# A change to a kernel

A Trainium2 kernel in raw Bass. Each change is traced through the code before it is run; then its result is given, and at the end why.

## The inputs

From the reference program:

~~~python
D_MODEL = 1024
BATCH = 1
SEQ = 512
DEPTH = 1
N_META = 16
D_MIX = 2 * D_MODEL
D_SSD = D_MIX // 2
SSD_HEAD_DIM = 64
SSD_HEADS = D_SSD // SSD_HEAD_DIM
SSD_GROUPS = 2
SSD_HEADS_PER_GROUP = SSD_HEADS // SSD_GROUPS
SSD_STATE = 128
SSD_CONV = 4
SSD_CHUNK = 256
D_XBC = D_SSD + 2 * SSD_GROUPS * SSD_STATE
D_S5 = D_MIX - D_SSD
S5_GROUP_WIDTH = 16
S5_GROUPS = D_S5 // S5_GROUP_WIDTH
S5_STATE = 64
D_FF = 4 * D_MODEL
D_IN_PROJ = D_SSD + D_XBC + SSD_HEADS + D_S5
NORM_EPS = 1e-5
DT_MIN = 0.001
DT_MAX = 0.1
_first_inputs = first_inputs
_narrow_inputs = first_inputs
DEPTH_2 = 2
CTX_LEN = 256
GRID_W = 64
CONV_DIM = 512
CONV_K = 31
NA_HEADS = 8
HEAD_DIM = 64
NA_DIM = NA_HEADS * HEAD_DIM
NA_KH_MAX = 8
NA_KW = 16
ROPE_THETA = 10000.0
FFN_DIM = 2816
FFN_CONV_K = 3
N_BRANCH = 2
EPS = 1e-6
GLU_END = 2 * CONV_DIM
QKV_END = GLU_END + 3 * NA_DIM
IN_DIM = QKV_END + N_BRANCH * D_MODEL
_drawn_inputs = setup_inputs
def setup_inputs(seed=0):
    out = dict(first_inputs(seed))
    for name, value in second_inputs(seed + 1).items():
        if name != "x":
            out[name + "_2"] = value
    return out
def setup_inputs(seed=0):
    import zlib
    import numpy as np
    out = dict(_drawn_inputs(seed))
    spreads = {}
    factors = {'lam_re': 6.675,
     'ctx_2': 2.748,
     'norm1_g_2': 8.0,
     'conv_dw_b_2': 8.0,
     'conv_ln_g_2': 8.0,
     'conv_ln_b_2': 8.0,
     'na_rpb_2': 8.0,
     'norm2_g_2': 6.392,
     'ffn_dw_b_2': 6.896,
     'final_norm_g_2': 2.837}
    for name, (base, spread) in spreads.items():
        noise = np.random.default_rng([zlib.crc32(name.encode()), seed]).standard_normal(out[name].shape)
        drawn = base * np.exp(spread * noise) if base else spread * noise
        out[name] = jnp.asarray(drawn.astype(out[name].dtype))
    for name, factor in factors.items():
        out[name] = (out[name] * factor).astype(out[name].dtype)
    return out
~~~

## The kernel

This version passes the check below. Parts that the changes do not touch are left out, as marked.

~~~python
import math
import numpy as np
import concourse.bass as bass
import concourse.mybir as mybir
from concourse.alu_op_type import AluOpType as ALU
F32 = mybir.dt.float32
F32R = mybir.dt.float32r
ACT = mybir.ActivationFunctionType
AX = mybir.AxisListType
P = 128
DM = 1024
NT = DM // P
SEQ, N_META = 512, 16
TM = SEQ + N_META
# ... lines 15 to 21 left out
LB = 8
NB = TM // LB
# ... lines 24 to 32 left out
GW, GH = 64, 8
# ... lines 34 to 36 left out
R = 4
# ... lines 38 to 42 left out
U_ADA = U_GLU + R
# ... lines 44 to 49 left out
    at = 0
# ... lines 51 to 60 left out
CONST = {"ident": 0, "ones": 128, "ones512": 256, "tri": 384, "rot": 512, "cos": 640, "sin": 1152, "keep": 1664}
NCONST = 1664 + NCH * CHUNK
class Steps:
    def __init__(self, sem, names, first=0):
        self.sem, self.names, self.n = sem, names, len(names)
        self.first, self.taken = first, 0
    def part(self, passes):
# ... lines 68 to 72 left out
    def past(self, step, i=0, back=0):
        return (i + (self.first + CREDIT - back)) * self.n + self.names.index(step) + 1
def build(nc, A, out):
    base, K = 16640, 1024
    def at(name, shape, offset, dt=F32):
        assert base + offset + int(np.prod(shape[1:])) * 4 <= 229368, name
        return nc.alloc_sbuf_tensor_at(name, shape, dt, offset=base + offset, align_bytes=4)
    def sem(name):
        return nc.alloc_semaphore(name)
    def steps(name, *names):
        s = Steps(sem(name), names)
        every_steps.append(s)
        return s
    every_steps = []
    wraw = at("wraw", [P, R, 8, P], 0)
    whi = at("whi", [P, R, 8, P], 16 * K, F32R)
    wlo = at("wlo", [P, R, 8, P], 32 * K, F32R)
    O_H, O_HC, O_X = 48 * K, 64 * K, 72 * K
    res = at("res", [P, NT, SEQ], O_H)
    resc = at("resc", [P, NT, CTX], O_HC)
# ... lines 93 to 103 left out
    O_M = O_V + NVEC * 4
    mod = at("mod", [P, 2, 48, 2], O_M)
    cs = at("cs", [P, 8, 2], O_M + 768)
    gm = at("gm", [P, 2, 2, 8, 2], O_M + 832)
    O_KC = O_M + 832 + 256
    kctx = at("kctx", [P, 4, CTX], O_KC)
    vctx = at("vctx", [P, 2, CONV], O_KC + 4 * K)
    SC = O_KC + 8 * K
    ps = nc.alloc_psum_tensor("ps", [P, 8, 512], F32)
    ident = cst[:, CONST["ident"]:CONST["ident"] + P]
# ... lines 114 to 120 left out
    def col(name, k=0):
        return vec[:, bass.ds(VEC[name][0] + k, 1)]
# ... lines 123 to 126 left out
    lo_done = [sem(f"w_lo{s}") for s in range(R)]
# ... lines 128 to 132 left out
    def slot(g, i=0, rb=0):
        return g % R, g // R + i * rb
    def raw_round(g, i=0, rb=0):
        return slot(g, i, rb)[1] + (N_ADA // R if g >= U_ADA else 0)
# ... lines 137 to 146 left out
    def split_hi(act, g, i=0, rb=0):
        if g >= N_UNITS:
            return
        s, rnd = slot(g, i, rb)
        act.wait_ge(landed[s], (raw_round(g, i, rb) + 1) * 16)
        act.wait_ge(unit_done[s], rnd + 1)
        act.activation(whi[:, s], wraw[:, s], ACT.Copy).then_inc(hi_done[s], 1)
    def split_lo(pool, g, i=0, rb=0):
        if g >= N_UNITS:
            return
        s, rnd = slot(g, i, rb)
        pool.wait_ge(hi_done[s], rnd + 1)
        pool.tensor_tensor(wlo[:, s], wraw[:, s], whi[:, s].bitcast(F32), ALU.subtract).then_inc(lo_done[s], 1)
    def pool_units(pool, U, n, per=4):
# ... lines 161 to 164 left out
    def act_units(act, U, n, per=4):
# ... lines 166 to 169 left out
    def pe_unit(pe, g, i, rb, xh, xl, T, nk=8, ready=None, dual=False, wide=False, c0=0):
        s, rnd = slot(g, i, rb)
        pe.wait_ge(lo_done[s], raw_round(g if g < U_GLU else g + R, i, rb) + (1 if g < U_GLU else 0))
        pe.wait_ge(acc_free[s], rnd + 1)
        parts = [(s, 0, T)] if not wide else [(2 * s, 0, T)] if T <= 512 else [(2 * s, 0, HALF), (2 * s + 1, HALF, TM)]
        last = None
        for kt in range(nk):
# ... lines 177 to 188 left out
    def read_out(g, i=0, rb=0, back=0):
        return slot(g, i, rb)[1] + 2 - back
# ... lines 191 to 198 left out
    n_sq, n_acc, n_sum, n_root, n_t, n_hi, n_lo, n_fin = (
        steps("norm_square", "sq"), steps("norm_squares_added", "acc"), steps("norm_sum", "sum"),
        steps("norm_root", "root"), steps("norm_scaled", "t"), steps("norm_hi", "hi"),
        steps("norm_lo", "lo"), steps("norm_in_place", "fin"))
    def norm_act(act, n, src, T, eps, ready=None, split=True, shift=None, dst=None):
        for kt in range(NT):
# ... lines 205 to 226 left out
    def norm_dve(dve, n, src, T, gain, split=True, shift=None, dst=None):
        a = nacc[:, 0:T]
        for kt in range(NT):
# ... lines 230 to 250 left out
        for kt in range(NT):
# ... lines 252 to 254 left out
            dve.wait_ge(n_hi.sem, n_hi.past("hi", h0 + kt))
# ... lines 256 to 267 left out
    TB = O_KC
# ... lines 269 to 281 left out
    s_conv = steps("conv", "conv")
    s_cz = sem("conv_pads_zero")
    s_dta, s_dtd = steps("dt_scalar", "exp", "ln"), steps("dt_vector", "absneg", "dt")
    s_xbc = steps("xbc_ready", "x")
# ... lines 286 to 289 left out
        for kt in range(NT):
# ... lines 291 to 295 left out
    def proj_act(act):
        def u_body(i):
            for j in range(4):
                s, rnd = slot(U_U + j, i, 1)
                act.wait_ge(unit_done[s], rnd + 2)
                act.activation(flat(uT[:, i * 4 + j], TM), acc(s, TM), ACT.Copy).then_inc(acc_free[s], 1)
                split_hi(act, U_U + j + R, i, 1)
        loop(act, 2, u_body)
        s, rnd = slot(U_DT)
# ... lines 305 to 313 left out
        def x_body(i):
            for j in range(4):
                m = i * 4 + j
                s, rnd = slot(U_XBC + j, i, 1)
                act.wait_ge(unit_done[s], rnd + 2)
                act.wait_ge(s_conv.sem, s_conv.past("conv", m, 2))
                act.activation(flat(cin[:, j % 2, 3:3 + TM], TM), acc(s, TM), ACT.Copy).then_inc(acc_free[s], 1)
# ... lines 321 to 324 left out
        def z_body(i):
            for j in range(4):
                s, rnd = slot(U_Z + j, i, 1)
                act.wait_ge(unit_done[s], rnd + 2)
                act.activation(zs[:, i * 4 + j], acc(s, SEQ), ACT.Silu).then_inc(acc_free[s], 1)
                split_hi(act, U_Z + j + R, i, 1)
        loop(act, 2, z_body)
    def proj_dve(dve):
        dve.memset(xbc[:, :, 0:FRONT], 0.0)
        dve.memset(ad[:, 1, 0:FRONT], 0.0)
        dve.wait_ge(s_dta.sem, s_dta.past("exp"))
        dve.wait_ge(acc_free[U_DT % R], U_DT // R + 2)
        dve.tensor_scalar(dty[:, :], dtx[:, :], -1.0, None, ALU.mult)
        dve.tensor_scalar(sp1[:, 0:1], sp1[:, 0:1], -1.0, None, ALU.mult)
        dve.memset(cin[:, :, 0:3], 0.0).then_inc(s_cz, 1)
        dve.drain()
        dve.tensor_tensor(dty[:, :], dty[:, :], dtx[:, :], ALU.min).then_inc(s_dtd.sem, 1)
        dve.wait_ge(s_dta.sem, s_dta.past("ln"))
        dve.scalar_tensor_tensor(ad[:, 1, FRONT:], dtx[:, :], 0.0, dty[:, :], ALU.max, ALU.add)
        dve.drain()
        dve.tensor_scalar(ad[:, 0], ad[:, 1], sp1[:, 0:1], None, ALU.mult)
        dve.drain()
        dve.tensor_tensor_scan(ad[:, 0], keep, ad[:, 0], 0.0, ALU.mult, ALU.add).then_inc(s_dtd.sem, 1)
        def body(i):
            for j in range(4):
                m = i * 4 + j
                dve.wait_ge(acc_free[(U_XBC + j) % R], read_out(U_XBC + j, i, 1))
                dve.wait_ge(s_xbc.sem, s_xbc.past("x", m, 2))
                o = cac[:, j % 2]
                dve.tensor_scalar(o, cin[:, j % 2, 0:TM], col("cw0", m), col("cb", m), ALU.mult, ALU.add)
                for k in range(1, 4):
                    dve.drain()
                    ins = dve.scalar_tensor_tensor(o, cin[:, j % 2, k:k + TM], col(f"cw{k}", m), o, ALU.mult, ALU.add)
# ... lines 358 to 373 stand in the diff
        dve.drain()
        for l in range(2):
            for k, off in ((0, 8), (1, 32)):
                g = colr(f"n{k + 1}{l}", 8).unsqueeze(2).to_broadcast([P, 8, 2])
                dve.tensor_scalar(gm[:, l, k], mod[:, l, off:off + 8], 1.0, None, ALU.add)
                dve.drain()
                dve.tensor_tensor(gm[:, l, k], gm[:, l, k], g, ALU.mult)
        dve.drain()
    Y = at("Y", [P, NT, NCH * CHUNK], O_HC)
    XS = O_X + 12288
    xc = at("xc", [P, XBC_TILES, CHUNK], XS)
    xdt = at("xdt", [P, 16, HEAD], XS + 6144)
    xe = at("xe", [P, 16, HEAD], XS + 10240)
    btok = at("btok", [P, 2, STATE], XS + 14336)
    cbm = at("cbm", [P, 2, CHUNK], XS + 15360)
    st = at("st", [P, 16, HEAD], XS + 16384)
    wd = at("wd", [P, 16, CHUNK], O_H)
    ce = at("ce", [P, 16, CHUNK], O_H + 8 * K)
    eb = at("eb", [P, 16, CHUNK], O_HH)
    d_v = steps("ssd_vector", "xc", "bt", "xdt", "dl", "xe", "wm", "yo", "state")
    d_p = steps("ssd_tensor", "xt", "bt", "bc", "y", "st")
    d_a = steps("ssd_scalar", "e", "w", "dte")
    d_g = steps("ssd_gpsimd", "ce")
    bc = ps[:, 4:8].rearrange("p a (h l) -> p (a h) l", h=4)
    def ssd_pe(pe):
        all_freed(pe, U_OUT1)
        def body(c):
            pe.wait_ge(d_v.sem, d_v.past("xc", c))
            pe.wait_ge(d_v.sem, d_v.past("state", c, 1))
            for m in range(8):
                last = pe.transpose(ps[:, m // 4, (m % 4) * P:(m % 4 + 1) * P], xc[:, m], ident)
            last.then_inc(d_p.sem, 1)
            for g in range(2):
                pe.transpose(ps[:, 2, g * P:(g + 1) * P], xc[:, 8 + g], ident)
            for k in range(2):
                pe.transpose(ps[:, 2, 256 + 16 * k:272 + 16 * k], ads[:, k], ident[0:16, 0:16])
# ... lines 410 to 412 left out
            for h in range(16):
                last = pe.matmul(bc[:, h], ident[0:16, h:h + 1].to_broadcast([16, P]), ads[:, 0], start=True, stop=True)
# ... lines 415 to 436 left out
    def ssd_pool(pool):
        def body(c):
# ... lines 439 to 441 left out
            for g in range(2):
                h = slice(8 * g, 8 * g + 8)
# ... lines 444 to 446 left out
    def ssd_dve(dve):
        s, rnd = slot(U_Z + 7)
# ... lines 449 to 451 left out
        def body(c):
            t = bass.ds(c * CHUNK, CHUNK)
# ... lines 454 to 474 left out
            for g in range(2):
                h = slice(8 * g, 8 * g + 8)
# ... lines 477 to 493 left out
    s_yg = steps("ssd_gated", "gated")
# ... lines 495 to 500 left out
    def add_dve(dve, U, n, dst, T, gate=None):
        def body(i):
            for j in range(4):
                s, rnd = slot(U + j, i, 1)
# ... lines 505 to 511 left out
                ins.then_inc(acc_free[s], 1)
        loop(dve, n, body)
        dve.drain()
    Z1, Z2, ZB = O_HC, SC + 4 * NT * TM, O_KC
    ej = at("ej", [P, 2, NPAIR, NB], Z1)
    cab = at("cab", [P, 2, 4, 2, 9, 16], Z1 + 16896)
    ba = at("ba", [P, 2, 4, LB, 16], Z1 + 26112)
    bat = at("bat", [P, 2, 4, P], Z1 + 30208)
    mt = at("mt", [P, 8, P], Z1 + 34304)
    pw = at("pw", [P, 2, 9, NPAIR], Z1 + 38400)
    bbar = at("bbar", [P, 2, NPAIR, 16], ZB)
    pm = at("pm", [P, 24, NPAIR], ZB + 4096)
    us = at("us", [P, TM], Z2)
    u2 = at("u2", [P, 8, LB, 16], Z2 + 2112)
    u3 = at("u3", [P, 8, NB], Z2 + 6208)
    spv = at("spv", [P, 2, 4, NB], Z2 + 8320)
    dec = at("dec", [P, 4, NB], Z2 + 10432)
    vv = at("vv", [P, 2, 4, NB], Z2 + 11488)
    sv = at("sv", [P, 2, 4, NB], Z2 + 13600)
    t1 = at("t1", [P, 576], Z2 + 15712)
    t2 = at("t2", [P, 576], Z2 + 18016)
    ka = at("ka", [16, 8, LB, 16], Z2 + 20320)
    bc5 = at("bc5", [P, 4, NPAIR, 16], Z2 + 24416)
    d5 = at("d5", [16, S5_G], Z2 + 32608)
    dd = at("dd", [16, 8, 16], Z2 + 32864)
    yg = at("yg", [P, SEQ], Z2 + 11488)
    y2 = at("y2", [P, LB, 8, 16], Z2 + 2112)
    assert Z2 + 33376 + base <= 229368
# ... lines 540 to 547 stand in the diff
    E8 = 18
    def q(k):
        return pm[:, k]
    def tt(dve, o, a, b, op):
        dve.tensor_tensor(o, a, b, op)
        dve.drain()
    def cmul(dve, o_re, o_im, a, b, ta, tb):
        tt(dve, ta, a[0], b[0], ALU.mult)
        tt(dve, tb, a[1], b[1], ALU.mult)
        tt(dve, o_re, ta, tb, ALU.subtract)
        tt(dve, ta, a[0], b[1], ALU.mult)
        tt(dve, tb, a[1], b[0], ALU.mult)
        tt(dve, o_im, ta, tb, ALU.add)
    def s5_param_act(act):
        act.wait_ge(s_5in, 48)
        act.wait_ge(s_yg.sem, s_yg.past("gated"))
        act.activation(q(LS), q(LS), ACT.Exp).then_inc(e_pa.sem, 1)
        act.wait_ge(e_pv.sem, e_pv.past("ls"))
        act.activation(q(MG), q(X1), ACT.Exp)
        act.activation(q(M8), q(X1), ACT.Exp, scale=8.0).then_inc(e_pa.sem, 1)
        act.wait_ge(e_pv.sem, e_pv.past("angle"))
        act.activation(q(SN), q(RR), ACT.Sin)
        act.activation(q(CN), q(Q1), ACT.Sin, bias=col("halfpi"), scale=-1.0).then_inc(e_pa.sem, 1)
    def s5_param_dve(dve):
        dve.wait_ge(s_5in, 48)
# ... lines 573 to 578 stand in the diff
        tt(dve, q(X1), q(LR), q(LS), ALU.mult)
        dve.tensor_tensor(q(TH), q(LI), q(LS), ALU.mult).then_inc(e_pv.sem, 1)
        dve.drain()
        dve.tensor_scalar(q(NN), q(TH), 1.0 / (2 * math.pi), ROUND, ALU.mult, ALU.add)
        dve.drain()
        dve.tensor_scalar(q(NN), q(NN), ROUND, None, ALU.subtract)
        dve.drain()
        dve.scalar_tensor_tensor(q(RR), q(NN), -TWO_PI_HI, q(TH), ALU.mult, ALU.add)
        dve.drain()
        dve.scalar_tensor_tensor(q(RR), q(NN), -TWO_PI_LO, q(RR), ALU.mult, ALU.add)
        dve.drain()
        dve.tensor_scalar(q(RR), q(RR), 3.1415925, -3.1415925, ALU.min, ALU.max)
        dve.drain()
        dve.scalar_tensor_tensor(q(Q1), q(RR), -1.0, q(RR), ALU.mult, ALU.max).then_inc(e_pv.sem, 1)
        dve.memset(pw[:, 0, 0], 1.0)
        dve.memset(pw[:, 1, 0], 0.0)
        dve.memset(ej[:, 0, :, 0:1], 1.0)
        dve.memset(ej[:, 1, :, 0:1], 0.0)
        dve.wait_ge(e_pa.sem, e_pa.past("sin"))
        tt(dve, pw[:, 0, 1], q(MG), q(CN), ALU.mult)
        tt(dve, pw[:, 1, 1], q(MG), q(SN), ALU.mult)
        tt(dve, q(Q1), q(LR), q(LR), ALU.mult)
        tt(dve, q(Q2), q(LI), q(LI), ALU.mult)
        tt(dve, q(DEN), q(Q1), q(Q2), ALU.add)
        dve.reciprocal(q(DEN), q(DEN))
        dve.tensor_scalar(q(AM), pw[:, 0, 1], -1.0, None, ALU.add)
        dve.drain()
        tt(dve, q(Q1), q(AM), q(LR), ALU.mult)
# ... lines 607 to 639 left out
    def s5_dve(dve):
        def body(i):
            pr = bass.ds(i * 4, 4)
            dve.drain()
            dve.wait_ge(f_p.sem, f_p.past("yt", i, 1))
            dve.wait_ge(f_a.sem, f_a.past("hi", i, 1))
# ... lines 646 to 654 left out
            for g in range(2):
                h = slice(64 * g, 64 * g + 64)
# ... lines 657 to 660 left out
            for g in range(2):
                h = slice(64 * g, 64 * g + 64)
# ... lines 663 to 666 left out
            dve.wait_ge(f_p.sem, f_p.past("u2", i))
            dve.tensor_copy(u2[0:NB].rearrange("p g k h -> p k g h"),
                                    ps[0:NB, 4:6].rearrange("p a (k g h) -> p (a k) g h", k=4, g=8)).then_inc(f_v.sem, 1)
            dve.wait_ge(f_p.sem, f_p.past("k", i))
            dve.wait_ge(f_d, (i + 1) * 128)
            dve.tensor_tensor(dd[:, :], ident[0:16, 0:16].unsqueeze(1).to_broadcast([16, 8, 16]),
                              d5[:, bass.ds(i * 8, 8)].unsqueeze(2).to_broadcast([16, 8, 16]), ALU.mult)
# ... lines 674 to 679 left out
            dve.wait_ge(f_p.sem, f_p.past("w", i))
            er, ei = ej[:, 0, pr], ej[:, 1, pr]
            wr, wi = (ps[:, b, 0:4 * NB].rearrange("p (q c) -> p q c", q=4) for b in (4, 5))
            ta, tb, tc, td = (t[:, o:o + 4 * NB].rearrange("p (q c) -> p q c", q=4) for t in (t1, t2) for o in (0, 288))
            dve.tensor_tensor(ta, wr, er, ALU.mult)
            dve.tensor_tensor(tb, wi, ei, ALU.mult)
            dve.tensor_tensor(tc, wi, er, ALU.mult)
            dve.tensor_tensor(td, wr, ei, ALU.mult).then_inc(f_v.sem, 1)
            dve.drain()
            dve.tensor_tensor(vv[:, 0], ta, tb, ALU.add)
            dve.tensor_tensor(vv[:, 1], tc, td, ALU.subtract)
            dve.drain()
            dm = dec[:, :].rearrange("p q c -> p (q c)")
            for r in range(2):
                dve.tensor_tensor_scan(sv[:, r].rearrange("p q c -> p (q c)"), dm, vv[:, r].rearrange("p q c -> p (q c)"), 0.0, ALU.mult, ALU.add)
            dve.drain()
            dve.tensor_tensor(ta, sv[:, 0], er, ALU.mult)
            dve.tensor_tensor(tb, sv[:, 1], ei, ALU.mult)
            dve.tensor_tensor(tc, sv[:, 0], ei, ALU.mult)
            dve.tensor_tensor(td, sv[:, 1], er, ALU.mult)
            dve.drain()
            n = NB - 1
            dve.tensor_tensor(spv[:, 0, :, 1:], ta[:, :, 0:n], tb[:, :, 0:n], ALU.subtract)
            dve.tensor_tensor(spv[:, 1, :, 1:], tc[:, :, 0:n], td[:, :, 0:n], ALU.add).then_inc(f_v.sem, 1)
            dve.drain()
            dve.wait_ge(f_p.sem, f_p.past("y", i))
            dve.tensor_copy(y2[0:NB].rearrange("p k g h -> p g k h"),
# ... lines 707 to 715 stand in the diff
        pe.wait_ge(s_m0, 1)
        all_freed(pe, U_GLU)
        def body(i):
            pe.wait_ge(f_a.sem, f_a.past("us", i))
            pe.wait_ge(f_v.sem, f_v.past("rot", i, 1))
            for k in range(LB):
                kk = LB - 1 - k
                last = pe.transpose(ps[0:NB, 4 + kk // 4, (kk % 4) * P:(kk % 4 + 1) * P], us[:, k::LB], ident)
            last.then_inc(f_p.sem, 1)
            pe.wait_ge(f_v.sem, f_v.past("ba", i))
            pe.wait_ge(f_a.sem, f_a.past("g", i, 1))
            for r in range(2):
                for p in range(4):
# ... lines 729 to 734 stand in the diff
                    last = pe.matmul(o, ba[:, r, p, 0], cab[:, r, p, :, 0:8].rearrange("p g k h -> p g (k h)"),
                                     start=r == 0, stop=r == 1)
            last.then_inc(f_p.sem, 1)
            pe.wait_ge(f_v.sem, f_v.past("u2s", i))
            pe.wait_ge(f_v.sem, f_v.past("y2s", i, 1))
            for g in range(8):
                last = pe.transpose(ps[:, 6 + g // 4, (g % 4) * NB:(g % 4 + 1) * NB],
                                    u2[0:NB, g].rearrange("p k h -> p (k h)"), ident[0:NB, 0:NB])
            last.then_inc(f_p.sem, 1)
            pe.wait_ge(f_a.sem, f_a.past("u3", i))
            for p in range(4):
                for r in range(2):
                    for g in range(2):
                        last = pe.matmul(ps[64 * g:64 * g + 64, 4 + r, p * NB:(p + 1) * NB],
                                         bat[:, r, p, 64 * g:64 * g + 64], u3[:, 2 * p + g], start=True, stop=True)
            last.then_inc(f_p.sem, 1)
            pe.wait_ge(f_v.sem, f_v.past("ka", i))
            ada_pe(pe, i, 0)
            pe.wait_ge(f_v.sem, f_v.past("sp", i))
            pe.wait_ge(f_d, (i + 2) * 128)
            for p in range(4):
                o = ps[0:NB, 6 + p // 2, (p % 2) * 256:(p % 2 + 1) * 256]
                for r in range(2):
                    pe.matmul(o, spv[:, r, p], cab[:, r, p, :, 1:9].rearrange("p g k h -> p g (k h)"), start=r == 0, stop=False)
                for g in range(2):
                    last = pe.matmul(o[:, g * P:(g + 1) * P], u3[:, 2 * p + g], mt[:, 2 * p + g], start=False, stop=g == 1)
            last.then_inc(f_p.sem, 1)
            ada_pe(pe, i, 1)
            pe.wait_ge(f_v.sem, f_v.past("y2s", i))
            for k in range(LB):
                last = pe.transpose(ps[:, k // 4, (k % 4) * NB:(k % 4 + 1) * NB],
# ... lines 766 to 771 stand in the diff
        def body(i):
            act.wait_ge(f_p.sem, f_p.past("u2", i, 1))
            act.activation(us[:, :], uT[:, i], ACT.Copy).then_inc(f_a.sem, 1)
            act.wait_ge(f_p.sem, f_p.past("bat", i))
            act.activation(bat[:, :], ps[:, 0:2].rearrange("p r (q m) -> p r q m", q=4), ACT.Copy).then_inc(f_a.sem, 1)
            act.wait_ge(f_p.sem, f_p.past("u3", i))
            act.wait_ge(f_p.sem, f_p.past("y", i, 1))
            act.activation(u3[:, :].rearrange("p (a g) c -> p a (g c)", a=2),
                                   ps[:, 6:8, 0:4 * NB], ACT.Copy).then_inc(f_a.sem, 1)
            act.wait_ge(f_v.sem, f_v.past("ka", i))
            act.wait_ge(f_p.sem, f_p.past("y", i, 1))
            for k in range(LB):
                r0 = 16 * (LB - 1 - k)
                act.dma_start(mt[r0:r0 + 16, :, 16 * k:], ka[:, :, 0:LB - k].rearrange("p g k h -> p g (k h)")).then_inc(f_d, 16)
            act.wait_ge(f_p.sem, f_p.past("yt", i))
            act.wait_ge(f_v.sem, f_v.past("lo", i, 1))
            for b in range(2):
                ins = act.activation(yg[:, :].rearrange("p (c k) -> p k c", k=LB)[:, 4 * b:4 * b + 4],
                                     ps[:, b, 0:4 * NB].rearrange("p (k c) -> p k c", k=4)[:, :, NB0:], ACT.Gelu)
# ... lines 791 to 796 stand in the diff
    sgl = at("sgl", [P, 2, SEQ], SC + 16 * K)
    s5o = at("s5o", [P, NT, SEQ], SC)
    def pairs_pe(pe, U, n, xh, xl, T):
        loop(pe, n, lambda i: [pe_unit(pe, U + j, i, 1, xh, xl, T) for j in range(4)])
    def glu_act(act):
        act.wait_ge(f_v.sem, f_v.past("lo", NT - 1))
        def body(i):
            for j in range(2):
                split_hi(act, U_GLU + 2 * j + R, i, 1)
                s, rnd = slot(U_GLU + 2 * j + 1, i, 1)
                act.wait_ge(unit_done[s], rnd + 2)
                act.wait_ge(acc_free[(U_GLU + 2 * j) % R], read_out(U_GLU + 2 * j, i, 1, 1))
                act.activation(sgl[:, j], ps[:, s, :], ACT.Sigmoid, bias=col("b_glu", i * 2 + j + 8)).then_inc(acc_free[s], 1)
                split_hi(act, U_GLU + 2 * j + 1 + R, i, 1)
        loop(act, 4, body)
    def glu_dve(dve):
        def body(i):
            for j in range(2):
                s, rnd = slot(U_GLU + 2 * j, i, 1)
                dve.wait_ge(unit_done[s], rnd + 2)
                dve.wait_ge(acc_free[(U_GLU + 2 * j + 1) % R], read_out(U_GLU + 2 * j + 1, i, 1))
                ins = dve.scalar_tensor_tensor(s5o[:, i * 2 + j], ps[:, s, :], col("b_glu", i * 2 + j), sgl[:, j], ALU.add, ALU.mult)
                ins.then_inc(acc_free[s], 1)
            dve.drain()
        loop(dve, 4, body)
    rl = at("rl", [P, 2, SEQ], SC)
    m_v, m_h, m_l = steps("mlp_square", "v"), steps("mlp_hi", "hi"), steps("mlp_lo", "lo")
    rv = at("rv", [P, 2, SEQ], SC + 4 * K)
# ... lines 825 to 833 left out
        for kt in range(NT):
            normed("mlp")(pe)(kt)
        loop(pe, 4, chunk)
    def mlp_act(act):
        act.wait_ge(n_hi.sem, n_hi.past("hi", hi_before[NORM["mlp"]] + NT - 1))
        def chunk(c):
            for m in range(8):
                s, rnd = slot(U_FF + m, c, 4)
# ... lines 842 to 847 left out
                act.activation(hhi[:, m], rv[:, m % 2], ACT.Copy).then_inc(m_h.sem, 1)
# ... lines 849 to 851 left out
    def mlp_dve(dve):
        def chunk(c):
            for m in range(8):
                dve.wait_ge(acc_free[(U_FF + m) % R], read_out(U_FF + m, c, 4))
                dve.wait_ge(m_h.sem, m_h.past("hi", c * 8 + m, 2))
                dve.tensor_tensor(rv[:, m % 2], rl[:, m % 2], rl[:, m % 2], ALU.mult).then_inc(m_v.sem, 1)
                dve.wait_ge(m_h.sem, m_h.past("hi", c * 8 + m))
# ... lines 859 to 861 left out
            for m in range(8):
                s, rnd = slot(U_FF + 8 + m, c, 4)
# ... lines 864 to 899 left out
    class Pass:
        def __init__(self, key, layer, lat, U):
# ... lines 902 to 907 left out
            def s(name, *names, passes):
                if name not in shared:
                    shared[name] = steps(name, *names)
                return shared[name].part(passes if full or name[:3] in ("qk_", "v_r", "v_t", "v_d") else 0)
# ... lines 912 to 917 left out
            self.c_a, self.c_p = s("conv_a", "sq", "root", "y", "hi", passes=1), s("conv_p", "mu", "var", passes=1)
# ... lines 919 to 923 left out
            self.o_p, self.o_a, self.o_v = (s(f"aout_{k}", k, passes=4) for k in ("t", "hi", "lo"))
            self.m_v, self.m_h = s("merge_v", "v", "lo", passes=8), s("merge_h", "hi", passes=8)
            self.f_a, self.f_v, self.f_h = (s("ffn_a", "a", "g", passes=22), s("ffn_v", "h", "lo", passes=22),
                                            s("ffn_s", "silu", "hi", passes=22))
# ... lines 928 to 931 left out
        def modv(self, part):
            return lambda kt: mod[:, self.l, bass.ds(part * 8 + kt, 1), self.ci]
# ... lines 934 to 939 left out
    def inproj_pe(pe, p, glu=True):
        n0 = p.norm(0)
        for kt in range(NT):
# ... lines 943 to 961 left out
        for j in range(4):
# ... lines 963 to 966 left out
            for b in range(p.T // P):
                last = pe.transpose(ps[:, 6 + j % 2, b * P:(b + 1) * P], vraw[:, j % 2, b * P:(b + 1) * P], ident)
            last.then_inc(p.v_p.sem, 1)
    def inproj_act(act, p, glu=True):
        T = p.T
        if glu:
            def gb(i):
                for j in range(2):
                    m = i * 2 + j
                    split_hi(act, p.U + 2 * j + R, i, 1)
                    s, rnd = slot(p.U + 2 * j + 1, i, 1)
# ... lines 978 to 982 left out
            def qb(i):
                for j in range(4):
                    s, rnd = slot(p.U + 8 + j, i, 1)
# ... lines 986 to 988 left out
                    ins = act.activation(raw[:, j % 2, 0:T], ps[:, s, 0:T], ACT.Copy)
# ... lines 990 to 993 left out
        else:
            for j in range(4):
                s, rnd = slot(p.U + j)
# ... lines 997 to 999 left out
                ins = act.activation(raw[:, j % 2, 0:T], ps[:, s, 0:T], ACT.Copy)
# ... lines 1001 to 1003 left out
        for j in range(4):
            s, rnd = slot(Uv + j)
# ... lines 1006 to 1009 left out
            ins = act.activation(bycol(vraw[:, j % 2, 0:T]) if p.lat else vraw[:, j % 2, 0:T], grid(a) if p.lat else a, ACT.Copy)
            ins.then_inc(acc_free[s], 1)
            split_hi(act, Uv + j + R)
    def inproj_dve(dve, p, glu=True):
        T = p.T
        if glu:
            dve.memset(ub[:, :, 0:PADT], 0.0)
            dve.memset(ub[:, :, PADT + T:2 * PADT + T], 0.0)
            def gb(i):
                for j in range(2):
                    m = i * 2 + j
                    s, rnd = slot(p.U + 2 * j, i, 1)
# ... lines 1022 to 1026 left out
        if p.lat:
            for part, dst in ((0, qT), (1, kT)):
                def qb(j2, part=part, dst=dst):
                    for jj in range(2):
                        j = j2 * 2 + jj
                        m = part * 4 + j
# ... lines 1033 to 1036 left out
                        if part == 0:
                            ins = dve.tensor_tensor(bycol(dst[:, j]), grid(rt[:, 0]), grid(rt[:, 1]), ALU.add)
                        else:
                            for a in range(2):
                                o = dst[:, j, 4 * P * a:4 * P * a + 2 * P].rearrange("p (c r) -> p c r", r=GH)
                                c = slice(32 * a, 32 * a + 32)
                                ins = dve.tensor_tensor(o, grid(rt[:, 0])[:, c], grid(rt[:, 1])[:, c], ALU.add)
                            dve.drain()
                            for m_, (lo, hi) in MIX.items():
                                dve.tensor_copy(dst[:, j, m_ * P:m_ * P + 64], dst[:, j, lo * P:lo * P + 64])
                                ins = dve.tensor_copy(dst[:, j, m_ * P + 64:m_ * P + P], dst[:, j, hi * P + 64:hi * P + P])
# ... lines 1048 to 1055 left out
        for j in range(4):
            dve.wait_ge(p.v_p.sem, p.v_p.past("t", j))
            v = ps[:, 6 + j % 2, 0:T].rearrange("p (b d) -> p b d", d=P)
            c = slice(j * P, (j + 1) * P)
# ... lines 1060 to 1066 left out
        if p.lat:
            for m_, (lo, hi) in MIX.items():
                dve.tensor_copy(vT[0:64, m_], vT[0:64, lo])
                dve.tensor_copy(vT[64:P, m_], vT[64:P, hi])
            dve.drain()
    def conv_pool(pool, p):
# ... lines 1073 to 1077 left out
        def tap(k):
            for m in range(2):
                o = co[:, m, 0:T]
                pool.drain()
                pool.tensor_tensor(ct[:, 0:T], ub[:, m, bass.ds(k + 1, T)], col(f"dw{l}", k * 4 + 4 + m).to_broadcast([P, T]), ALU.mult)
# ... lines 1083 to 1087 left out
    def conv_tap(dve, p, k):
        for m in (2, 3):
            o = co[:, m, 0:p.T]
            dve.scalar_tensor_tensor(o, ub[:, m, bass.ds(k, p.T)], col(f"dw{p.l}", k * 4 + m), o, ALU.mult, ALU.add)
    def conv_dve(dve, p):
# ... lines 1093 to 1101 left out
        ins = dve.tensor_tensor(cn_(p), co[:, :, 0:T], ps[:, 7, 0:T].unsqueeze(1).to_broadcast([P, 4, T]), ALU.subtract)
# ... lines 1103 to 1116 left out
        dve.wait_ge(p.c_a.sem, p.c_a.past("hi"))
# ... lines 1118 to 1120 left out
    def conv_act(act, p):
# ... lines 1122 to 1131 left out
        act.activation(hhi[:, 0:4, 0:T], cn_(p), ACT.Copy).then_inc(p.c_a.sem, 1)
# ... lines 1133 to 1140 left out
    def attn_pe(pe, p):
# ... lines 1142 to 1144 left out
        def body(hp):
            pe.wait_ge(p.a_st.sem, p.a_st.past("st", hp))
            def scores(u):
                h, j = u // nj, u % nj
                d = slice(64 * h, 64 * h + 64)
# ... lines 1150 to 1158 left out
            def turn(u):
                pe.wait_ge(p.a_exp.sem, p.a_exp.past("exp", hp * n + u))
                pe.wait_ge(p.a_pt.sem, p.a_pt.past("copied", hp * n + u, 2))
                for b in range(nb):
                    last = pe.transpose(ps[:, 6 + u % 2, b * P:(b + 1) * P], pex[:, u % 2, b * P:(b + 1) * P], ident)
                last.then_inc(p.a_turn.sem, 1)
            def values(u):
# ... lines 1166 to 1168 left out
                for b in range(nb):
                    c = bass.ds(hp * P + 64 * h, 64)
# ... lines 1171 to 1184 left out
        for m in range(4):
# ... lines 1186 to 1188 left out
            for j in range(nj):
                last = pe.transpose(ps[:, 6 + m % 2, j * P:(j + 1) * P], osb[:, j, m * P:(m + 1) * P], ident)
            last.then_inc(p.o_p.sem, 1)
        pe.wait_ge(p.o_v.sem, p.o_v.past("lo", 3))
    def attn_act(act, p):
# ... lines 1194 to 1196 left out
        def body(hp):
# ... lines 1198 to 1206 left out
            for u in range(n):
# ... lines 1208 to 1211 left out
                act.activation(pT[:, u % 2, 0:W], ps[:, 6 + u % 2, 0:W], ACT.Copy).then_inc(p.a_pt.sem, 1)
        loop(act, 4, body)
        for m in range(4):
# ... lines 1215 to 1217 left out
            act.activation(grid(o) if p.lat else o, bycol(src) if p.lat else src, ACT.Copy).then_inc(p.o_a.sem, 1)
    def attn_dve(dve, p):
# ... lines 1220 to 1226 left out
        def body(hp):
# ... lines 1228 to 1243 left out
            def outp(u):
# ... lines 1245 to 1253 left out
                dve.tensor_scalar(osb[:, j, bass.ds(hp * P + 64 * h, 64)], ps[:, u % 2, 0:64],
# ... lines 1255 to 1263 left out
        for m in range(4):
            dve.wait_ge(p.o_a.sem, p.o_a.past("hi", m))
# ... lines 1266 to 1275 left out
    def gates_act(act, p):
        def body(i):
            for j in range(4):
                s, rnd = slot(p.U + 20 + j, i, 1)
# ... lines 1280 to 1286 left out
    def merge_act(act, p):
        def body(i):
            for j in range(4):
# ... lines 1290 to 1292 left out
                act.activation(mhi[:, m, 0:p.T], mv[:, j % 2, 0:p.T], ACT.Copy).then_inc(p.m_h.sem, 1)
        loop(act, 2, body)
    def merge_dve(dve, p):
        T = p.T
        all_freed(dve, p.U + 36)
        def body(i):
            for j in range(4):
                m = i * 4 + j
                s, rnd = slot(p.U + 36 + j, i, 1)
# ... lines 1302 to 1308 left out
                dve.wait_ge(p.m_h.sem, p.m_h.past("hi", m))
# ... lines 1310 to 1318 left out
        for kt in range(NT):
# ... lines 1320 to 1325 left out
    def ffn_act(act, p):
        T, l = p.T, p.l
        for U, D, t0, n in ffn_units(p):
            def body(i):
                for j in range(2):
                    t = i * 2 + (t0 + j)
                    for k, name in enumerate("ag"):
                        s, rnd = slot(U + 2 * j + k, i, 1)
                        act.wait_ge(unit_done[s], rnd + 2)
                        act.wait_ge(p.f_v.sem, p.f_v.past("h", t, 2))
                        act.activation(fa[:, j, k, 0:T], ps[:, s, 0:T], ACT.Identity,
                                                 scale=col(f"fw1{l}", t + 22 * k), bias=col(f"fb{l}", t + 22 * k)).then_inc(p.f_a.sem, 1)
# ... lines 1338 to 1341 left out
                    act.activation(hhi[:, i * 2 + j, 0:T], fs[:, j, 1, 0:T], ACT.Copy).then_inc(p.f_h.sem, 1)
            loop(act, n // 2, body)
            act_units(act, D, 2)
    def ffn_dve(dve, p, last=False):
        T, l = p.T, p.l
        for U, D, t0, n in ffn_units(p):
            def body(i):
                for j in range(2):
                    t = i * 2 + (t0 + j)
                    for k, name in enumerate("ag"):
                        s = slot(U + 2 * j + k)[0]
                        dve.wait_ge(p.f_a.sem, p.f_a.past(name, t))
# ... lines 1354 to 1360 left out
                    dve.wait_ge(p.f_h.sem, p.f_h.past("hi", t))
# ... lines 1362 to 1401 left out
    with nc.Block() as block:
        @block.sync
        def _(sp):
# ... lines 1405 to 1407 left out
            def load(g, row, i=0, rb=0):
                s = g % R
                if g >= R:
                    sp.wait_ge(lo_done[s], raw_round(g, i, rb))
                sp.dma_start(wraw[:, s], A["stream"][row]).then_inc(landed[s], 16)
            def segment(g, row, n):
                loop(sp, n // R, lambda i: [load(g + j, i * R + (row + j), i, 1) for j in range(R)])
                for j in range(n - n % R, n):
                    load(g + j, row + j)
            for g in range(R):
                load(g, g)
            segment(R, R, U_ADA - R)
            def ada(i):
                for j in range(R):
                    s, rnd = slot(U_ADA + j, i, 1)
                    sp.wait_ge(lo_done[s], rnd)
                    sp.dma_start(wraw[:, s], A["w_ada"][i * R + j]).then_inc(landed[s], 16)
            loop(sp, N_ADA // R, ada)
            segment(U_ADA, U_ADA, N_B1 - U_ADA)
            segment(N_B1, N_B1, N_LAYER)
            segment(N_B1 + N_LAYER, N_B1, N_LAYER)
            segment(U_KV, N_B1 + N_LAYER + 12, 8)
            segment(U_KV + 8, N_B1 + N_LAYER, N_LAYER)
            sp.wait_ge(n_fin.sem, n_fin.past("fin", 2 * NT - 1))
            sp.dma_start(out, res[:, :]).then_inc(s_out, 16)
            sp.wait_ge(s_out, 16)
        @block.tensor
        def _(pe):
            pe.wait_ge(s_cst, 32)
            norm_pe(pe, NORM["mix"], TM)
            proj_pe(pe)
            ssd_pe(pe)
            norm_pe(pe, NORM["ssd"], SEQ)
            pe.wait_ge(d_v.sem, d_v.past("state", NCH - 1))
            add_pe(pe, U_OUT1, 2, hhi, hlo, SEQ, ready=normed("ssd")(pe))
# ... lines 1443 to 1449 stand in the diff
            norm_pe(pe, NORM["mlp"], SEQ)
            mlp_pe(pe)
            norm_pe(pe, NORM["final1"], SEQ)
            for p in passes:
                full = p.key != "c1"
                norm_all("pe", p, 0)(pe)
                inproj_pe(pe, p, full)
                if full:
                    attn_pe(pe, p)
                    gates_pe(pe, p)
                    conv_pe(pe, p)
                    merge_pe(pe, p)
                    add_pe(pe, p.U + 44, 2, mhi, mlo, p.T, ready=lambda kt: pe.wait_ge(p.m_v.sem, p.m_v.past("lo", kt)))
                    norm_all("pe", p, 1)(pe)
                    ffn_pe(pe, p)
            norm_pe(pe, NORM["final2"], SEQ)
        @block.scalar
        def _(act):
            act.wait_ge(s_cst, 32)
            act.activation(cs[:, :], colr("c", 16).rearrange("p (k c) -> p k c", c=2), ACT.Silu).then_inc(s_cs, 1)
            act.wait_ge(s_in, 16)
            norm_act(act, NORM["mix"], lambda kt: xin[:, kt], TM, "eps5")
            for g in range(R):
                split_hi(act, g)
            proj_act(act)
            ssd_act(act)
            act.wait_ge(d_p.sem, d_p.past("y", NCH - 1))
# ... lines 1477 to 1550 left out
                    pool_units(pool, p.U, 2)
                else:
                    pool_units(pool, p.U, 5)
                    conv_pool(pool, p)
                    pool_units(pool, p.U + 20, 24 if p is passes[-1] else 25)
def consts():
    c = np.zeros((P, NCONST), np.float32)
    i = np.arange(P)
    c[:, CONST["ident"]:][:, :P] = np.eye(P)
    c[:, CONST["ones"]:][:, :P] = 1 / DM
    c[:, CONST["ones512"]:][:, :P] = 1 / CONV
    c[:, CONST["tri"]:][:, :P] = i[:, None] <= i[None, :]
    r = np.zeros((P, P))
    for m in range(P):
        if m % 32 < 16:
            r[m + 16, m] = -1
        else:
            r[m - 16, m] = 1
    c[:, CONST["rot"]:][:, :P] = r
    half = DH // 2
    inv = (np.float32(10000.0) ** (-np.arange(0, half, 2, dtype=np.float32) / half)).astype(np.float32)
    t = np.arange(SEQ)
    pos = np.where((i % DH < half)[:, None], (t // GW)[None], (t % GW)[None]).astype(np.float32)
    ang = (pos * inv[i % 16][:, None]).astype(np.float32)
    c[:, CONST["cos"]:][:, :SEQ] = np.cos(ang)
    c[:, CONST["sin"]:][:, :SEQ] = np.sin(ang)
    c[0:16, CONST["keep"]:] = np.arange(NCH * CHUNK) % CHUNK != 0
    return c
# ... lines 1579 to 1584 stand in the diff
        w = w.reshape(P, -1)
        if w.shape[1] < 8 * P:
            w = np.concatenate([w, np.zeros((P, 8 * P - w.shape[1]), w.dtype)], 1)
        units.append(w)
    w = a["w_in"][0]
    o_dt = DM + XBC_TILES * P
    dt = np.concatenate([w[:, o_dt:o_dt + 16], np.zeros((DM, P - 16), w.dtype)], 1)
    for part in (w[:, o_dt + 16:], dt, w[:, DM:o_dt], w[:, :DM]):
        for u in tiles(part):
            add(u)
    wo, glu = a["w_out"][0], tiles(a["w_glu"][0])
    for u in tiles(wo[:DM]):
        add(u)
    for m in range(NT):
        add(glu[m])
        add(glu[m + NT])
    for u in tiles(wo[DM:]):
        add(u)
    up = tiles(a["w_up"][0])
    for c in range(4):
        for m in range(8):
            add(up[c * 8 + m])
        for u in tiles(a["w_down"][0][c * DM:(c + 1) * DM]):
            add(u)
    assert len(units) == N_B1
    for l in range(2):
        w = tiles(a["w_in_2"][l])
        for m in range(4):
# ... lines 1613 to 1616 left out
        co, na = tiles(a["w_conv_out_2"][l]), tiles(a["w_na_out_2"][l])
        for m in range(20, 36):
            add(w[m])
        for m in range(NT):
            add(np.concatenate([co[m], na[m]], 1))
        for u in tiles(a["w_out_2"][l]):
            add(u)
        up = tiles(a["w_up_2"][l])
        for t0, n in CHUNKS2:
# ... lines 1626 to 1628 left out
            for u in tiles(a["w_down_2"][l][t0 * P:(t0 + n) * P]):
                add(u)
    return np.stack(units).reshape(-1, P, 8, P)
def packed_vectors(a):
    v = np.zeros((P, NVEC), np.float32)
    def put(name, x):
        o, n = VEC[name]
        v[:, o:o + n] = np.asarray(x).reshape(n, P).T
    def pad(x):
        return np.concatenate([x, np.zeros(P - len(x), x.dtype)])
# ... lines 1639 to 1644 left out
    put("dskip", np.repeat(a["d_ssd"][0], HEAD))
    put("g_final", a["g_final"])
    put("gf2", a["final_norm_g_2"])
    v[:, VEC["c"][0]:][:, :16] = np.stack([a["c_2"][0].reshape(8, P), a["c_ctx_2"].reshape(8, P)], 1).reshape(16, P).T
# ... lines 1649 to 1660 left out
        for k in range(3):
            put(f"fw{k}{l}", a["ffn_dw_2"][l, k])
        put(f"fb{l}", a["ffn_dw_b_2"][l])
    return v
def window_bias(rpb):
    tile0 = [np.arange(16 * t, 16 * t + 16) for t in range(4)]
    stored = [tile0[0], tile0[1], None, None, tile0[2], tile0[3]]
    for m, (lo, hi) in MIX.items():
        stored[m] = np.concatenate([stored[lo][:8], stored[hi][8:]])
    rows = np.arange(GH)
    b = np.full((2, NH, 4, P, 2 * P), NEG, np.float32)
    for j in range(4):
        qc, qr = np.repeat(tile0[j], GH), np.tile(rows, 16)
        kc = np.concatenate([stored[WIN_AT[j]], stored[WIN_AT[j] + 1]])
        kc, kr = np.repeat(kc, GH), np.tile(rows, 32)
        start = np.clip(qc - 8, 0, GW - 16)
        inside = (kc[None] >= start[:, None]) & (kc[None] < start[:, None] + 16)
        dr = kr[None] - qr[:, None] + 7
        dc = np.where(inside, kc[None] - qc[:, None] + 15, 0)
        b[:, :, j] = np.where(inside, rpb[:, :, dr, dc], np.float32(NEG))
    return b.reshape(2, 4, 2, 4, P, 2 * P).transpose(0, 1, 4, 2, 3, 5)
def arrays_of(a):
    a = {k: np.asarray(v) for k, v in a.items()}
    h0 = np.concatenate([a["meta_tokens"], a["x"][0]], 0)
    fm = lambda x: x.T.reshape(-1, P, x.shape[0]).transpose(1, 0, 2)
    pair = lambda x: x.reshape(NPAIR, P).T
    lam = np.stack([pair(a["lam_re"][0]), pair(a["lam_im"][0]), pair(np.repeat(a["log_step"][0], S5_P))], 1)
    b = [a[k][0].reshape(NPAIR, P, S5_H).transpose(1, 0, 2) for k in ("b_re", "b_im")]
# ... lines 1689 to 1695 stand in the diff
def kernel(**inputs):
    import concourse.bacc as bacc
    from concourse.bass_utils import run_bass_kernel_spmd
    nc = bacc.Bacc("TRN2", target_bir_lowering=False, num_devices=1)
    arrays = arrays_of(inputs)
    A = {k: nc.dram_tensor(k, v.shape, F32, kind="ExternalInput").ap() for k, v in arrays.items()}
    out = nc.dram_tensor("outT", (P, NT, SEQ), F32, kind="ExternalOutput").ap()
    build(nc, A, out)
    r = run_bass_kernel_spmd(nc, [arrays], core_ids=[0])
    got = r.results[0]["outT"]
    return np.ascontiguousarray(got.transpose(2, 1, 0)).reshape(1, SEQ, DM)
~~~

## The check

Each version is built for the chip and then run in the instruction-level simulator with its race detector on. The run must end, and the outputs must be finite and agree with the reference within bounds. A version can fail by a data race, a semaphore race, a deadlock, NaN or inf, wrong values, a read of memory that it has not written, or a refusal by the build. The simulator fills memory that was never written with NaN and refuses most reads of bytes that still belong to an earlier tile. The race detector takes semaphore waits and drains, with what follows from them, as order. Queue order serves between TensorE's matmuls and transposes, except in the row-tile case below; on another engine it does not order a compute instruction's write after an earlier compute instruction's read, whatever the distance. It also counts as data races, when nothing orders them, two engines on one PSUM bank and 32-partition quadrant, reads included; two matmuls from different row tiles of one tiling mode into one bank and quadrant; and two Pool instructions in which different Q7 cores both read or both write the same 16 partitions, the cores being counted from each operand's start partition. A wait on an engine's compute instruction covers its earlier compute instructions. Most reads of SBUF or PSUM bytes last written under another tensor's name are refused, padding included.

## Change 1, to the kernel above

~~~diff
--- before.py
+++ after.py
@@ -358,16 +358,38 @@
                 ins.then_inc(s_conv.sem, 1)
                 dve.drain()
         loop(dve, 3, body)
-    s_ac, s_cs = sem("ada_columns_copied"), sem("silu_c")
+    s_cs = sem("silu_c")
+    ZA1, ZA2 = O_HC + 40704, O_KC + 7168
+    ar = [at(f"ar{h}", [P, 256], z) for h, z in enumerate((ZA1, ZA2))]
     def ada_pe(pe, i, part):
         for j in range(R):
             g = U_ADA + 4 * part + j
             s, rnd = slot(g, i, 3)
             pe.wait_ge(landed[s], (rnd + 1) * 16)
-            for kt in range(8):
-                last = pe.matmul(ps[:, 3, 8 * part + 2 * j:8 * part + 2 * j + 2], wraw[:, s, kt], cs[:, kt], start=kt == 0, stop=kt == 7)
+            w = wraw[:, s].rearrange("p (k a) m -> p k (a m)", k=2)
+            for k in range(2):
+                last = pe.matmul(ps[32 * part:32 * part + 2, 3, :], cs[:, 2 * j + k], w[:, k],
+                                 start=j + k == 0, stop=j == R - 1 and k == 1)
             last.then_inc(lo_done[s], 1)
+    def ada_act(act, i):
+        for part in range(3):
+            h = slice(32 * part, 32 * part + 2)
+            s, rnd = slot(U_ADA + 4 * part + 3, i, 3)
+            act.wait_ge(lo_done[s], rnd + 1)
+            act.activation(ar[0][h], ps[h, 3, 0:256], ACT.Copy)
+            ins = act.activation(ar[1][h], ps[h, 3, 256:512], ACT.Copy)
+        ins.then_inc(f_a.sem, 1)
+        act.wait_ge(f_p.sem, f_p.past("cols", i))
+        cols = ps[:, 3, :].rearrange("p (j a c) -> p a j c", j=4, a=4)[:, 0:3, :, 0:2]
+        act.activation(mod[:, :].rearrange("p l m c -> p (l m c)")[:, bass.ds(i * 24, 24)].rearrange("p (a j c) -> p a j c", a=3, j=4),
+                       cols, ACT.Copy).then_inc(f_a.sem, 1)
+    def ada_turn(pe, i):
+        pe.wait_ge(f_a.sem, f_a.past("rows", i))
+        for j in range(4):
+            last = pe.transpose(ps[:, 3, j * P:(j + 1) * P], ar[j // 2][:, (j % 2) * P:(j % 2 + 1) * P], ident)
+        last.then_inc(f_p.sem, 1)
     def ada_dve(dve):
+        dve.wait_ge(f_a.sem, f_a.past("ada", NT - 1))
         for l in range(2):
             b = colr(f"bada{l}", 48).unsqueeze(2).to_broadcast([P, 48, 2])
             dve.tensor_tensor(mod[:, l], mod[:, l], b, ALU.add)
@@ -540,8 +562,8 @@
     s_5in = sem("s5_inputs")
     e_pa, e_pv = steps("s5_param_scalar", "step", "mag", "sin"), steps("s5_param_vector", "ls", "angle", "done")
     f_v = steps("s5_vector", "ba", "u2s", "ka", "rot", "sp", "y2s", "lo")
-    f_p = steps("s5_tensor", "u2", "bat", "k", "u3", "w", "y", "yt")
-    f_a = steps("s5_scalar", "us", "bat", "u3", "g", "hi")
+    f_p = steps("s5_tensor", "u2", "bat", "k", "u3", "w", "y", "yt", "cols")
+    f_a = steps("s5_scalar", "us", "bat", "u3", "g", "hi", "rows", "ada")
     f_d = sem("s5_kernel_moved")
     s_m0 = sem("s5_zeroed")
     LR, LI, LS, X1, X8, TH, NN, RR, CN, SN, MG, M8, DEN, AM, CR, CI, Q1, Q2 = range(18)
@@ -573,6 +595,8 @@
         s, rnd = slot(U_OUT1 + 7)
         dve.wait_ge(unit_done[s], rnd + 2)
         dve.memset(cab[:, :], 0.0)
+        dve.memset(ar[0][:, :], 0.0)
+        dve.memset(ar[1][:, :], 0.0)
         dve.memset(spv[:, :, :, 0:1], 0.0)
         dve.memset(mt[:, :], 0.0).then_inc(s_m0, 1)
         dve.wait_ge(e_pa.sem, e_pa.past("step"))
@@ -707,9 +731,6 @@
                                     ps[0:NB, 6:8].rearrange("p a (g k h) -> p (a g) k h", g=4, k=8)).then_inc(f_v.sem, 1)
             dve.wait_ge(f_a.sem, f_a.past("hi", i))
             dve.tensor_tensor(hlo[:, i], yg[:, :], hhi[:, i].bitcast(F32), ALU.subtract).then_inc(f_v.sem, 1)
-            s, rnd = slot(U_ADA + 11, i, 3)
-            dve.wait_ge(lo_done[s], rnd + 1)
-            dve.tensor_copy(mod[:, :].rearrange("p l m c -> p (l m c)")[:, bass.ds(i * 24, 24)], ps[:, 3, 0:24]).then_inc(s_ac, 1)
             dve.drain()
         loop(dve, NT, body)
     def s5_pe(pe):
@@ -729,6 +750,7 @@
                     last = pe.transpose(ps[:, r, p * P:(p + 1) * P], ba[:, r, p].rearrange("p k h -> p (k h)"), ident)
             last.then_inc(f_p.sem, 1)
             pe.wait_ge(f_v.sem, f_v.past("ka", i, 1))
+            pe.wait_ge(f_a.sem, f_a.past("ada", i, 1))
             for p in range(4):
                 o = ps[0:16, 2 + p // 2, (p % 2) * 256:(p % 2 + 1) * 256]
                 for r in range(2):
@@ -766,6 +788,7 @@
                                     y2[0:NB, k].rearrange("p g h -> p (g h)"), ident[0:NB, 0:NB])
             last.then_inc(f_p.sem, 1)
             ada_pe(pe, i, 2)
+            ada_turn(pe, i)
         loop(pe, NT, body)
     def s5_act(act):
         act.wait_ge(s_m0, 1)
@@ -791,6 +814,7 @@
             ins.then_inc(f_a.sem, 1)
             act.drain()
             act.activation(hhi[:, i], yg[:, :], ACT.Copy).then_inc(f_a.sem, 1)
+            ada_act(act, i)
         loop(act, NT, body)
     def s5_ready(pe):
         return lambda kt: pe.wait_ge(f_v.sem, f_v.past("lo", kt))
@@ -1443,7 +1467,7 @@
             s5_pe(pe)
             for kt in range(NT):
                 pe.wait_ge(f_v.sem, f_v.past("lo", kt))
-            pe.wait_ge(s_ac, NT)
+            pe.wait_ge(f_a.sem, f_a.past("ada", NT - 1))
             pairs_pe(pe, U_GLU, 4, hhi, hlo, SEQ)
             norm_pe(pe, NORM["s5"], SEQ)
             add_pe(pe, U_OUT2, 2, xhi, xlo, SEQ, ready=normed("s5")(pe))
@@ -1579,6 +1603,9 @@
 def tiles(w):
     k, m = w.shape
     return w.reshape(k // P, P, m // P, P).transpose(2, 1, 0, 3)
+def rows_of_512(w):
+    n, k, m = w.shape
+    return w.reshape(n, k // 256, 2, P, m // 512, 512).transpose(0, 4, 1, 3, 2, 5).reshape(-1, P, 8, P)
 def unit_stream(a):
     units = []
     def add(w):
@@ -1689,7 +1716,7 @@
     c = [a[k][0].transpose(0, 2, 1).reshape(NPAIR, P, S5_H).transpose(1, 0, 2) for k in ("c_re", "c_im")]
     out = {
         "x0T": fm(h0), "ctxT": fm(a["ctx_2"][0]), "vecs": packed_vectors(a), "consts": consts(),
-        "stream": unit_stream(a), "w_ada": np.concatenate([tiles(a["w_ada_2"][l]) for l in range(2)]),
+        "stream": unit_stream(a), "w_ada": rows_of_512(a["w_ada_2"]),
         "attn_bias": window_bias(a["na_rpb_2"]), "s5_lam": lam, "s5_bc": np.stack(b + c, 1), "s5_d": a["d_s5"][0].T,
     }
     return {k: np.ascontiguousarray(v) for k, v in out.items()}
~~~

### Trace

1. Hunks in order.
 - Hunk 1 (358): drops `s_ac`. Adds `ar0`/`ar1` [P,256] at `ZA1`/`ZA2`. `ada_pe` becomes [P,2] stationary by [P,512] moving into `ps[32*part:32*part+2, 3, :]`. Adds `ada_act` and `ada_turn`, and a wait in `ada_dve`.
 - Hunk 2 (540): `f_p` gains "cols" (8 names), `f_a` gains "rows","ada" (7 names).
 - Hunk 3 (573): two memsets of `ar`.
 - Hunk 4 (707): the DVE loses its `lo_done` wait and its `mod` copy.
 - Hunk 5 (729): the PE waits "ada" back 1 before the k matmuls.
 - Hunk 6 (766): `ada_turn` after part 2.
 - Hunk 7 (791): `ada_act` after "hi".
 - Hunk 8 (1443): the PE waits "ada" instead of `s_ac`.
 - Hunks 9, 10 (1579, 1689): `rows_of_512` lays out `w_ada`.

2. Weight layout. [2,1024,6144] reshapes to (2,4,2,128,12,512), and transposes to (layer, block 12, quarter 4, p, half 2, 512). That is 96 rows of [128, 1024], as with `tiles` (2×48). Row index = 48·l + 4·block + j. SP loads `A["w_ada"][i * R + j]` in order, and trip i of the S5 loop takes 12 rows, hence blocks 3i, 3i+1, 3i+2. Unit j, half k holds input rows 256j+128k+p, which is kt = 2j+k. `cs[:, 2 * j + k]` matches. The rearrange "p k (a m)" recovers [p,2,512]. The eight matmuls cover K = 1024.

3. Accumulation flags. `start=j + k == 0` is true only at j=0,k=0; stop only at j=3,k=1. The group is 512 fp32 = 2 KiB, exactly bank 3. The Trainium skill's PSUM page says a first matmul clears bits over the bank times the quadrants written. Part 0 clears quadrant 0, part 1 quadrant 1, part 2 quadrant 2, so no part disturbs another. No other matmul enters bank 3 inside one part: `ada_pe` issues its eight back to back. Start partitions are 0, 32 and 64, legal column tiles, and K is all 128 rows, so no two row tiles meet.

4. Transposing back. `ar` holds rows 32·part+c, with c in 0..1, and 512 columns over two tensors. `ar[j // 2][:, (j % 2) * P:...]` gives columns 128j..128j+127. After the transpose, `ps[m, 3, 128j + 32a + c]` is block a, tile j, conditioning c. `cols` splits 512 as (4,4,32), and takes a 0..2 and c 0..1. The target, 24 columns at 24i, splits as (a=3, j=4, c=2): tile 4a+j within 12 tiles. Both sides are [128,3,4,2] fp32. For i=0 this is l=0 tiles 0..11; for i=4, offset 96 begins l=1; for i=7, 168..191 ends the 192 columns. The values are right.

5. Is any transposed input unwritten? The transpose contracts all 128 partitions of `ar`, but the ACT writes only six rows. `dve.memset(ar[0][:, :], 0.0)` and its twin precede the `mt` memset, whose completion increments `s_m0`. The check's rule makes a wait cover earlier instructions, and both `act.wait_ge(s_m0, 1)` and `pe.wait_ge(s_m0, 1)` stand before the loops. The other rows are zero under the `ar` names.

6. Placement. `ej` is 16896 bytes. `pw` begins at Z1+38400 and is 2·9·32·4 = 2304, ending at 40704, where `ar0` starts; it ends at 41728. `bbar` is 4096 and `pm` 24·32·4 = 3072, ending at `O_KC` + 7168, where `ar1` starts; it ends at 8192 = `SC`. Neither overlaps an S5 temporary at Z1, ZB or Z2. The tail of `ar0` runs past `st`: O_X+32768 is 106496, while `ar0` spans 106240..107264. What begins after it is in the omitted lines 93 to 103. Two [P,8,528] tensors at `O_X` would reach 107520, but the definitions are not printed, so this remains a small doubt. Old uses of the tail of `st` end before the memsets: the DVE first waits for `unit_done` of U_OUT1+7, and the PE waited for the last "state" before that projection.

7. Step counts. ACT increments `f_a` in trip order us, bat, u3, g, hi, rows, ada: seven, in the order of the names. The first `ada_act` increment is on the last of six copies, the second on the `mod` copy. PE increments `f_p` u2, bat, k, u3, w, y, yt, cols: eight, in order. `past` multiplies by `self.n`, so all old waits rescale. How the credit is given is omitted, but it is formed by `every_steps`, to which both are appended.

8. Can the ACT wait on `lo_done` be met early? For slot s of U_ADA+4·part+3, the three parts share a slot with rounds rnd, rnd+1, rnd+2. PE's `last.then_inc(lo_done[s], 1)` brings it to rnd+1 after that part's last unit. SP reloads only after that count, and PE cannot use the next round until `landed` arrives, so the counts are sequential. Waiting on j=3's last matmul covers j=0..2 on the same engine. This closes.

9. Bank 3 conflicts. The k matmuls write `ps[0:16, 2 + p // 2, ...]`, including bank 3 quadrant 0; the DVE consumes these before "ka", and PE waits "ka" before part 0. ACT reaches `ada_act` after "yt", when PE may be writing part 2 in quadrant 2. ACT is then reading quadrants 0 and 1, which the PSUM page allows in one bank. It reads quadrant 2 only after that part's `lo_done`. Could part 1 still be writing while ACT reads quadrant 1? No: `lo_done` for part 1 is awaited, and part 1 precedes "yt" on PE.

10. The transposes write all four quadrants of bank 3. PE first waits "rows", which covers all six ACT reads. ACT reads `cols` after "cols". The next k matmuls write bank 3 after "ada" back 1: trip 1 waits for trip 0's copy, trip 7 for trip 6's, trip 0 uses credit. After the loop, "ada" NT-1 holds PE before U_GLU uses bank 3. Every pair is ordered.

11. `ar` reuse. ACT rewrites it in trip i+1, after having waited for "cols" i, so PE's reads are over. PE reads after "rows". A later overwrite by the GLU or norm stages follows ACT or PE signals issued after the last "cols"; the exact lines of those stages are partly omitted.

12. Deadlock? ACT in trip i needs part 2 and then "cols"; PE in `ada_turn` needs only "rows". Part 2 needs `landed`, SP needs `lo_done` of part 1. PE's trip i+1 wait for "us" comes after "ada" i on ACT, which needs nothing of PE's trip i+1. No cycle.

13. The removed DVE wait. Did it order anything else? The next DVE trip opens with `f_p.past("yt", i, 1)` and `f_a.past("hi", i, 1)`, covering PE and ACT reads of S5 buffers. The only PE work past "yt" in the trip reads `wraw`, `cs`, `ar` and `ident`, none written by the DVE loop. `ada_dve` reads `mod`, now written by ACT, after "ada" NT-1.

14. Legality. ACT reads fp32 PSUM and writes fp32 SBUF, with starts at 0, 32 and 64. `cs` was written by ACT ahead of norm increments that PE consumed. Moving size is 512, the tensor engine page's limit.

15. Forecast. The riskiest access is the full-bank transpose into bank 3 just after ACT's reads; `pe.wait_ge(f_a.sem, f_a.past("rows", i))` closes it. The residual doubt is the unprinted neighbour of `ar0`. The version should pass.

Verdict before the run: it passes the check (chance of passing: 87 in 100).

### Result

The version passed the check.

## Why change 1 passed

A near version failed with a data race:

~~~text
PsumBankConflict: PSUM bank conflict (core 0): PE WRITE(ps) and the earlier PE WRITE(ps) both use PSUM bank 3, partitions 0-31, and nothing orders them: the earlier instruction is PE instruction #1815 and engine PE is only synchronized with PE instructions through #1811. PSUM collision: two Tensor Engine matmuls from different row tiles (stationary operands at SBUF partitions 0 and 32, tiling mode 32x128) write the same PSUM bank quadrant (partitions 0-127 and 0-127) without ordering. The PE array runs different row tiles of one tiling mode concurrently; on trn2 this is NRT error 1004 (PSUM_COLLISION) at 4 or more fp32 columns per matmul and silently wrong sums at 1-2 columns.
[cut]
~~~

From that version to this one:

~~~diff
--- before.py
+++ after.py
@@ -381,12 +381,11 @@
         ins.then_inc(f_a.sem, 1)
         act.wait_ge(f_p.sem, f_p.past("cols", i))
-        act.activation(mod[:, :].rearrange("p l m c -> p (l m c)")[:, bass.ds(i * 24, 24)], ps[:, 3, 0:24], ACT.Copy).then_inc(f_a.sem, 1)
+        cols = ps[:, 3, :].rearrange("p (j a c) -> p a j c", j=4, a=4)[:, 0:3, :, 0:2]
+        act.activation(mod[:, :].rearrange("p l m c -> p (l m c)")[:, bass.ds(i * 24, 24)].rearrange("p (a j c) -> p a j c", a=3, j=4),
+                       cols, ACT.Copy).then_inc(f_a.sem, 1)
     def ada_turn(pe, i):
         pe.wait_ge(f_a.sem, f_a.past("rows", i))
-        for part in range(3):
-            h = slice(32 * part, 32 * part + 2)
-            for j in range(4):
-                c = 8 * part + 2 * j
-                last = pe.transpose(ps[:, 3, c:c + 2], ar[j // 2][h, (j % 2) * P:(j % 2 + 1) * P], ident[h, h])
+        for j in range(4):
+            last = pe.transpose(ps[:, 3, j * P:(j + 1) * P], ar[j // 2][:, (j % 2) * P:(j % 2 + 1) * P], ident)
         last.then_inc(f_p.sem, 1)
     def ada_dve(dve):
@@ -597,4 +596,6 @@
         dve.wait_ge(unit_done[s], rnd + 2)
         dve.memset(cab[:, :], 0.0)
+        dve.memset(ar[0][:, :], 0.0)
+        dve.memset(ar[1][:, :], 0.0)
         dve.memset(spv[:, :, :, 0:1], 0.0)
         dve.memset(mt[:, :], 0.0).then_inc(s_m0, 1)
~~~

The place most easily broken is the turn of the row results back into columns. Parts 0, 1 and 2 leave their rows at partitions 0, 32 and 64 of `ar`, and the turned columns all go to bank 3.

The near version transposed each part alone: `ar[j // 2][h, ...]` with `ident[h, h]`, where `h = slice(32 * part, 32 * part + 2)`. Those operands start at partitions 0, 32 and 64, so the transposes sit in different row tiles, and all write `ps[:, 3, c:c + 2]` across partitions 0-127. The message names the first such pair, stationary operands at SBUF partitions 0 and 32, tiling mode 32x128. Queue order on TensorE does not serve across row tiles of one tiling mode that write one PSUM bank and quadrant; the message states this rule, and the Trainium skill's PSUM page agrees.

This version transposes `ar[j // 2][:, (j % 2) * P:(j % 2 + 1) * P]` against the full `ident`. All 128 partitions are contracted, so there is one row tile, and queue order suffices. That makes the unused rows of `ar` inputs, hence `dve.memset(ar[0][:, :], 0.0)` and its twin, ordered through `s_m0`. The wider columns then need the `cols` rearrangement before the copy into `mod`.

`ada_pe` is safe too: K is 128, and its parts differ only in column tile.

The trace in hindsight. The forecast was right. Step 3 (no two row tiles meet in `ada_pe`), with steps 5 and 10, carries the pass; step 5's full contraction also keeps `ada_turn` to one row tile, though step 15 named ACT's reads as the riskiest neighbour and not the row tiles. Steps 2, 4 and 6 recount correctly: 96 rows, 24 columns per trip ending at 191, `ar0` at Z1+40704, `ar1` ending at `SC`. Step 6 rested on left-out buffer definitions and step 11 on left-out later stages; step 7's credit is also unprinted. The pass settles those doubts for the simulator only; a run on a chip is not run.

To carry over. When small results lying at different 32-partition starts are transposed or multiplied into one PSUM bank, check the start partition and K of each TensorE operand for different row tiles; if all partitions are contracted instead, check that the unused rows were written first.
